# A change to a kernel

A Trainium2 kernel in raw Bass. Each change is traced through the code before it is run; then its result is given, and at the end why.

## The inputs

From the reference program:

~~~python
D_MODEL = 1024
BATCH = 1
SEQ = 256
DEPTH = 2
EXPAND = 2
D_INNER = EXPAND * D_MODEL
N_MEM = 256
EPS = 1e-6
NEG = -1e30
BIG = 1e30
POOL_WINDOWS = (2, 4, 8, 16)
POOL_WIDTH = 3 * D_INNER // 8
POOL_GROUP = POOL_WIDTH // len(POOL_WINDOWS)
RET_HEADS = 4
RET_DK = 128
RET_DV = 192
RET_CHUNK = 128
ROPE_BASE = 10000.0
MEM_HEADS = 4
MEM_DH = 128
MEM_WIDTH = MEM_HEADS * MEM_DH
NSA_HEADS = 12
NSA_KV = 2
NSA_HPG = NSA_HEADS // NSA_KV
NSA_DH = 128
CMP_BLOCK = 32
CMP_STRIDE = 16
CMP_HIDDEN = 256
SLC_BLOCK = 64
SLC_TOPK = 8
WINDOW = 512
NSA_QBLOCK = 32
REL_BUCKETS = 32
REL_MAX_DIST = 128
EVEN_SPLITS = (POOL_WIDTH, RET_HEADS * RET_DK, RET_HEADS * RET_DK, RET_HEADS * RET_DV, MEM_WIDTH, D_INNER)
ODD_SPLITS = (NSA_HEADS * NSA_DH,) + (NSA_KV * NSA_DH,) * 6 + (3 * NSA_HEADS, MEM_WIDTH, D_INNER)
EVEN_COLS = sum(EVEN_SPLITS)
ODD_COLS = sum(ODD_SPLITS)
GRID_W = 64
NA_HEADS = 8
NA_HEAD_DIM = 64
NA_WIN_ROWS = 8
NA_WIN_COLS = 16
MLA_HEADS = 8
MLA_Q_RANK = 384
def setup_inputs(seed=0):
    out = dict(first_inputs(seed))
    for name, value in second_inputs(seed + 1).items():
        if name != "x":
            out[name + "_2"] = value
    return out
def setup_inputs(seed=0):
    import zlib
    import numpy as np
    out = dict(_drawn_inputs(seed))
    spreads = {}
    factors = {'mem_norm_g': 8.0,
     'od_cmp_pe': 3.039,
     'od_cmp_b1': 8.0,
     'norm_mix_2': 7.392,
     'na_rpb_2': 6.171,
     'mla_q_norm_2': 8.0,
     'mla_kv_norm_2': 8.0,
     'norm_moe_2': 3.784,
     'norm_ple_2': 178.154,
     'norm_final_2': 181.211}
    for name, (base, spread) in spreads.items():
        noise = np.random.default_rng([zlib.crc32(name.encode()), seed]).standard_normal(out[name].shape)
        drawn = base * np.exp(spread * noise) if base else spread * noise
        out[name] = __import__('jax').numpy.asarray(drawn.astype(out[name].dtype))
    for name, factor in factors.items():
        out[name] = (out[name] * factor).astype(out[name].dtype)
    return out
~~~

## The kernel

This version passes the check below. Parts that the changes do not touch are left out, as marked.

~~~python
from contextlib import ExitStack
import itertools
import numpy as np
import concourse.bass as bass
from concourse import mybir
ALU = mybir.AluOpType
ACT = mybir.ActivationFunctionType
F32 = mybir.dt.float32
AX = mybir.AxisListType.X
P = 128
T = 256
TT = T // P
D = 1024
KC = D // P
EPS = 1e-6
NEG = -1e30
RING = 12
SLOT = 2048
RH, RDK, RDV = 4, 128, 192
# ... lines 20 to 41 left out
def const_arrays():
    i = np.arange(P)
    cols = [np.eye(P, dtype=np.float32)]
# ... lines 45 to 49 left out
    tok = np.arange(T).reshape(TT, P).T
# ... lines 51 to 86 left out
        self.eng, self.sem, self.base, self.n, self.saved = eng, sem, 0, 0, []
# ... lines 88 to 115 left out
    take = lambda: [fill.pop(0)] if fill else []
# ... lines 117 to 122 left out
def paired(heads, fill):
    fill = list(fill)
    take = lambda: [fill.pop(0)] if fill else []
# ... lines 126 to 133 left out
EVEN = ([("norm", 0), ("normT", 0), ("norm", 1), ("uT", 0)] + proj("e_mk", 0) + [("normT", 1)]
        + proj("e_mk", 1) + proj("e_mv", 0) + [("bias", 0), ("uT", 1)] + proj("e_xq", 0, 1) + proj("e_mv", 1)
        + attention(MH, proj("e_gate", 6, 7) + proj("e_rq", 0, 1) + proj("e_rk", 0))
        + proj("e_rk", 1) + proj("e_za", 2) + proj("e_rv", 0) + [("qkT", i) for i in range(4)] + proj("e_rv", 1, 2)
        + proj("e_za", 1)
        + [("RS", 0)] + proj("e_gate", 3) + [("RS", 1), ("RO", 0)] + proj("e_gate", 4)
        + [("RS", 2), ("RT", 0), ("RO", 1)] + proj("e_gate", 5)
        + [("RS", 3), ("RT", 1), ("RO", 2)] + proj("e_za", 0) + proj("e_gate", 0)
        + [("RT", 2), ("RO", 3)] + proj("e_gate", 1)
        + [("RT", 3)] + proj("e_gate", 2) + proj("pool", 0, 1, 2) + [("out", 0)])
ODD = (proj("o_mk", 0) + [("T1", 2)] + proj("o_mk", 1) + proj("o_mv", 0) + [("uT", 2)] + proj("o_xq", 0, 1) + proj("o_mv", 1)
       + attention(MH, proj("o_gate", 6, 7) + proj("o_kc", 0) + proj("o_vc", 0) + proj("o_ks", 0))
       + proj("o_kw", 0) + [("cmp", 0)] + proj("o_vs", 0) + [("cmpT", 0)] + proj("o_vw", 0) + proj("o_gl", 0)
       + proj("o_q", 0) + [("cmpO", 0)]
       + [("NS", 0)] + proj("o_q", 1)
       + [e for h, f in enumerate([("o_gate", 0), ("o_q", 2), ("o_gate", 1), ("o_q", 3), ("o_gate", 2), ("o_q", 4),
                                   ("o_gate", 3), ("o_q", 5), ("o_gate", 4), ("o_gate", 5), None, None])
# ... lines 151 to 155 left out
_NA.insert(_NA.index(("proj", "ga", 3)), ("latent", 0))
# ... lines 157 to 165 left out
def task_at(l, name, i):
    if l is None:
        k = FIRST_TASKS.index((name, i))
        return k, k % PBANKS, k // PBANKS + 1
    k = LAYER_TASKS.index((name, i))
# ... lines 171 to 177 left out
            2: [(256 * i, P) for i in range(4)]}
OUT_BANK = {0: 4, 1: 0, 2: 4}
OUT_CHUNKS = {0: [12, 14, 6, 8, 10, 0, 2, 4], 1: [12, 14, 0, 2, 4, 6, 8, 10], 2: [0, 2, 4, 6]}
# ... lines 181 to 187 stand in the diff
        name, i = entry[1:]
        n = SHARE.get(name, 1)
        return [(name, i // n)] if i % n == 0 else []
# ... lines 191 to 201 left out
def slots_of(units, start=0):
    at = {}
    for u in units:
        at[u] = start
        start += 1 + (u[0] in SPLIT)
# ... lines 207 to 212 left out
SPLIT_FIRST = [u for u in FIRST_UNITS if u[0] in SPLIT]
HEADS = [("pg", 0), ("pg", 3)]
EARLY = [("nav", 0), ("nav", 1)]
SPLIT_LAYER = [u for u in LAYER_UNITS + PLE_UNITS if u[0] in SPLIT and u not in HEADS]
AHEAD = 3
def with_outs(plan):
    out = []
    for e in plan:
# ... lines 221 to 226 left out
        elif e == ("out", 1):
# ... lines 228 to 230 left out
            k = out.index(("proj", "o_gate", 5))
            out.insert(k + 1, ("outu", 1, 0))
            out.insert(out.index(("NT", NH - 2)) + 1, ("outu", 1, 1))
# ... lines 234 to 238 left out
def with_splits(plan, at):
# ... lines 240 to 246 left out
    for n, k in enumerate(tasks):
        unit = unit_of(plan[k])
        if unit[0] in SPLIT and unit not in HEADS + EARLY:
# ... lines 250 to 254 left out
                where = tasks[m] + 1 if m == n - 1 else tasks[m + 1]
            put.setdefault(where, []).append(("split", *unit))
    out = []
    for k, e in enumerate(plan):
# ... lines 259 to 264 stand in the diff
_tail = ODD_PLAN.index(("proj", "o_gate", 5)) + 1
_w = [("split", "out", 1, i) for i in range(8)]
_g = [("outu", 1, i) for i in range(8)]
# ... lines 268 to 271 left out
_cmp = ODD_PLAN.index(("cmp", 0))
ODD_PLAN_V = ODD_PLAN[:_cmp - 1] + [ODD_PLAN[_cmp], ODD_PLAN[_cmp - 1]] + ODD_PLAN[_cmp + 1:]
assert ODD_PLAN[_cmp - 1][0] == "split"
for _h in range(NH - 1):
    ODD_PLAN_V.insert(ODD_PLAN_V.index(("NS", _h)) + 1, ("NF", _h))
_k = ODD_PLAN_V.index(("NS", NH - 1))
ODD_PLAN_V[_k - 1:_k + 1] = [("NS", NH - 1), _w[2], ("NF", NH - 1)]
ODD_PE = list(ODD)
for _h in range(NH - 1):
    _k = ODD_PE.index(("NT", _h))
# ... lines 282 to 288 left out
_k = LAYER_PLAN.index(("LN", 0)) + 1
LAYER_PLAN[_k:_k] = _late
LAST = (4, 4, 2)
def build(nc, a, out, at):
    ctx = ExitStack()
    with ctx:
        def sem(name):
            return ctx.enter_context(nc.semaphore(name))
        start = (nc.sbuf_base + 31) // 32 * 32
        ring = ctx.enter_context(nc.sbuf_tensor("ring", [P, RING * SLOT], F32))
        WORDS = 28500
# ... lines 300 to 302 left out
        big_r = nc.alloc_sbuf_tensor_at("big_r", [P, WORDS], R32, offset=start + 4 * RING * SLOT)
        banks = [ctx.enter_context(nc.psum_tensor(f"bank{i}", [P, 512], F32)) for i in range(8)]
# ... lines 305 to 308 left out
        def take(words):
            top[0] += words
            assert top[0] <= WORDS, top[0]
            return top[0] - words
        def view(off, rows, *dims, start=0):
            n = int(np.prod(dims))
            v = big[start:start + rows, off:off + n]
            if len(dims) == 1:
                return v
            names = "abcd"[:len(dims)]
            return v.rearrange(f"p ({' '.join(names)}) -> p {' '.join(names)}",
                               **{c: d for c, d in zip(names, dims)})
        def strided(off, rows, *dims):
            return bass.AP(big, off, [[WORDS, rows]] + [list(d) for d in dims])
# ... lines 323 to 326 left out
        uT = view(take(KC * T), P, KC, T)
        take(KC * T)
        uT_r, uTh_r = (big_r[:, v_at:v_at + KC * T].rearrange("p (k t) -> p k t", k=KC)
                       for v_at in (uT_at, uT_at + KC * T))
        ncon = sum(n for _, n in at.values())
# ... lines 332 to 349 left out
        G_r = big_r[:, G_at:G_at + 20 * T].rearrange("p (k t) -> p k t", k=20)
        memx = view(G_at, P, TT, D)
        memT_at = take(KC * T)
        memT = view(memT_at, P, KC, T)
# ... lines 354 to 359 stand in the diff
        xq_at = take(3072)
        e_xq, e_mk, e_mv = (view(xq_at + 1024 * i, P, *d) for i, d in enumerate([(4, T), (4, T), (TT, 512)]))
        pooled = view(xq_at, P, 8, T)
        rr_at = take(2048)
# ... lines 364 to 370 stand in the diff
        gst = take(2 * TT * 6 + 2 * TT * 2 + 8)
        gn6, gn2 = view(gst, P, 2, TT, 6), view(gst + 24, P, 2, TT, 2)
        gnr = view(gst + 32, P, 2, TT)
# ... lines 374 to 377 left out
        o_xq, o_mk, o_mv = (view(qT_at + 1024 * i, P, *d) for i, d in enumerate([(4, T), (4, T), (TT, 512)]))
        ksw = view(memT_at + D, P, 2, NKV, T)
        vsw_at = G_at + 16 * T
# ... lines 381 to 386 stand in the diff
        Xc = view(X_at, P, 2, CB, CPAD)
        hs = view(qT_at + 10 * T, P, 2, T)
        o_P, o_pT = view(X_at, P, 2, TT, T), view(u_at, P, 2, TT, T)
        npT = [u_at + 1024 * i for i in range(2)]
        cz_at = sx_at + 4 * S_W
# ... lines 392 to 395 left out
        assert cz_at + 544 + T <= sx_at + 3072
# ... lines 397 to 399 left out
        yb = view(sx_at, P, TT, D)
        top[0] = memT_at
# ... lines 402 to 437 left out
        grow = view(arena, P, P)
        perow = view(arena + 128, 64, P)
# ... lines 440 to 442 left out
        consts_in, rows_in, table_in = (sem(n) for n in ("consts_in", "rows_in", "table_in"))
# ... lines 444 to 454 left out
        rows_clear, setup_psum, setup_sb = sem("rows_clear"), sem("setup_psum"), sem("setup_sb")
        norm_ss, norm_rstd, u_ready = ([sem(f"{n}_tile{t}") for t in range(TT)] for n in ("norm_ss", "norm_rstd", "u_ready"))
        y_ready, rT_v, rT_s = sem("y_ready"), sem("rawT_vector"), sem("rawT_scalar")
        uT_psum, uT_ready, uTl_ready = sem("uT_psum"), sem("uT_ready"), sem("uT_low")
# ... lines 459 to 468 left out
        r_sc, r_att, r_o, r_var, r_rstd, r_on, r_tp, r_y = (
            sem("ret_" + n) for n in ("scores", "att", "o", "var", "rstd", "on", "oT_psum", "y"))
        pooled_ready = sem("pooled")
# ... lines 472 to 485 left out
                "out", "scattered", "x"))
        ple_pT, ple_pTs = sem("ple_pT_psum"), sem("ple_pT")
        v_step, s_step, g_step = sem("vector_step"), sem("scalar_step"), sem("pool_step")
# ... lines 489 to 494 stand in the diff
        waited = sem("waited")
        def stand(eng):
            eng.sem_inc(waited, 1)
        N1, N2 = len(FIRST_TASKS), len(LAYER_TASKS)
        def done_count(l, k):
            return k + 1 if l is None else N1 + k + 1 + l * N2
        def wait_done(eng, l, name, i):
            eng.wait_ge(proj_done, done_count(l, task_at(l, name, i)[0]))
        def wait_evicted(eng, l, name, i):
            _, b, n = task_at(l, name, i)
# ... lines 505 to 509 left out
        def slot_at(l, unit, second=False):
            if l is None:
# ... lines 512 to 515 left out
        def split_at(l, unit):
            return SPLIT_FIRST.index(unit) if l is None else \
                len(SPLIT_FIRST) + SPLIT_LAYER.index(unit) + l * len(SPLIT_LAYER)
# ... lines 519 to 527 left out
        def g_high(j, c):
            if j == 0:
                off = rqT_at + c * T if c < 8 else rr_at + (c - 8) * T
# ... lines 531 to 534 left out
            return big_r[:, off:off + 2 * T].rearrange("p (k t) -> p k t", k=2)
        def slot_words(s, n, words=ring):
            return words[:, s * SLOT:s * SLOT + n]
        def split_norm(l, j):
            return j - 1 if l is None else 2 + j // 2 + 2 * l
        def att_at(l, h):
            return h if l is None else 2 * MH + h + l * (NAH + MLH)
        def norm_at(l, j):
            return j if l is None else 4 + j + 3 * l
        def normT_at(l, j):
            return j if l is None else 3 + j + 3 * l
        def rows_at(l, j):
            return j if l is None else 3 + j + 2 * l
        def out_at(l, j):
            return j if l is None else 2 + l
        def layer_gains(l):
            return gT[:, GC_L + l * GL:GC_L + (l + 1) * GL]
        G_OF = {"e_gate": lambda i: (P, 2 * i),
                "o_gate": lambda i: (P, 2 * i)}
# ... lines 554 to 556 left out
        def _(sp):
# ... lines 558 to 561 left out
            for l in range(LAYERS):
                r = GC_L + l * GL
                for c, (name, n) in zip((0, 8, 16, 24, 27), (("norm_mix_2", 8), ("norm_moe_2", 8), ("norm_ple_2", 8),
                                                             ("mla_q_norm_2", 3), ("mla_kv_norm_2", 2))):
                    src = bass.AP(a[name].tensor, l * n * P, [[P, n], [1, P]])
                    sp.dma_start(grow[r + c:r + c + n, :], src).then_inc(rows_in, 16)
            w = Ring()
            e_off = dict(e_za=0, e_rq=768, e_rk=1280, e_rv=1792, e_xq=2560, e_gate=3072)
            o_off = dict(o_q=0, o_kc=1536, o_vc=1792, o_ks=2048, o_vs=2304, o_kw=2560, o_vw=2816, o_gl=3072,
                         o_xq=3108, o_gate=3620)
# ... lines 572 to 587 left out
            for unit in FIRST_UNITS:
# ... lines 589 to 608 left out
                if unit == ("o_kc", 0):
                    wait_done(sp, None, "o_mv", 1)
# ... lines 611 to 687 left out
        def _(pe):
            mm = nc.tensor.matmul
            w = Ring()
            class Unit:
                before = 1
                def __init__(s, l=None, split=None, double=False, late=False):
                    s.slot, rnd, _ = w.next()
# ... lines 695 to 698 left out
                    elif split:
                        if split in HEADS:
                            s.low = (heads_low, HEADS.index(split) + 1 + l * len(HEADS))
                        else:
                            s.low = (lo_ready, split_at(l, split) + 1)
                        s.high, rnd, _ = w.next()
# ... lines 705 to 737 left out
            def tr(dst, src):
                rows = src.shape[0]
                return nc.tensor.transpose(dst, src, ident[0:rows, 0:rows])
            def norm_T(l, j):
# ... lines 742 to 747 stand in the diff
                                     u[:, t, k * P:(k + 1) * P])
                    ins.then_inc(uT_psum, 1)
            def half_T(t, half, src):
                for k in range(4):
                    c = (4 * half + k) * P
                    ins = tr(banks[4 + 2 * t + half][:, k * P:(k + 1) * P], src[:, t, c:c + P])
# ... lines 754 to 760 left out
            coming = [None]
            def wait_uT(l, j):
                coming[0] = split_norm(l, j)
            def arrived(k):
                pe.wait_ge(uTl_ready, 2 * KC * coming[0] + KC + k + 1)
                if k == KC - 1:
                    coming[0] = None
            def tile_ready(l, j, t, k):
                pe.wait_ge(uTl_ready, 2 * KC * split_norm(l, j) + KC * t + k + 1)
            def product(dst, terms, start, stop):
                for n, (lhsT, rhs) in enumerate(terms):
                    ins = unit[0].mark(mm(dst, lhsT, rhs, start=start and n == 0, stop=stop and n == len(terms) - 1))
                return ins
            def feat(bank, n, src, k_n, chunks=2, wv=None):
                width = n // chunks
# ... lines 776 to 785 stand in the diff
                            terms = [((unit[0].at(P, k_n, n) if wv is None else wv)[:, k, cols], src[:, k, :])]
                        ins = product(bank[0:width, c * T:(c + 1) * T], terms, k == 0, k == k_n - 1)
                return ins
            def tok(bank, n, src, k_n, wv=None):
# ... lines 790 to 799 stand in the diff
                            terms = [(src[:, k, toks], (unit[0].at(P, k_n, n) if wv is None else wv)[:, k, :])]
                        ins = product(bank[:, t * T:t * T + n], terms, k == 0, k == k_n - 1)
                return ins
# ... lines 803 to 809 left out
            def project(l, name, i):
                k, b, n = task_at(l, name, i)
                if i % SHARE.get(name, 1) == 0:
                    unit[0] = Unit(l, (name, i) if name in SPLIT else None)
# ... lines 814 to 823 stand in the diff
                    ins = feat(bank, 3 * NH, uT, KC, chunks=1)
                elif name == "lat":
                    ins = tok(bank, LATC, uT, KC)
                elif name == "pool":
                    pe.wait_ge(pooled_ready, 3)
                    wv = U.at(P, 6, RDV)
                    for c in range(2):
                        ins = pool_chunk(bank[:, c * T:(c + 1) * T], 2 * i + c, wv)
                elif name == "wq":
# ... lines 833 to 835 left out
                    for kk in range(3):
                        ins = U.mark(mm(bank[:, 0:384], lnq[:, kk, (i % 2) * P:(i % 2 + 1) * P], wv[:, kk, :],
                                        start=kk == 0, stop=kk == 2))
                elif name == "wkv":
                    wv = U.at(P, 2, 512)
                    if i % 3 < 2:
                        for kk in range(2):
                            for hh in range(2):
                                c0 = (2 * (i % 3) + hh) * P
                                ins = U.mark(mm(bank[hh * MLN:(hh + 1) * MLN, 0:T], wv[:, kk, c0:c0 + MLN],
                                                lnkv[:, kk, :], start=kk == 0, stop=kk == 1))
                    else:
                        for t in range(TT):
                            for kk in range(2):
                                vals = wv[:, kk, :].rearrange("p (h s) -> p h s", h=4)[:, :, MLN:MLN + MLV]
                                ins = mm(bank[:, t * T:(t + 1) * T].rearrange("p (h s) -> p h s", h=4),
                                         lnkv[:, kk, t * P:(t + 1) * P], vals, start=kk == 0, stop=kk == 1)
                elif name in ("ya", "yb"):
                    src, h0 = (naT, 0) if name == "ya" else (mlT, NAH)
                    wv = U.at(P, 4, 512)[:, :, (i % 2) * 256:(i % 2 + 1) * 256]
                    for k in range(4):
                        if i == 0:
                            pe.wait_ge(pv_read, att_at(l, h0 + 2 * k + 1) + 1)
                        for c in range(2):
                            ins = U.mark(mm(bank[:, c * T:(c + 1) * T], wv[:, k, c * P:(c + 1) * P], src[:, k, :],
                                            start=k == c == 0, stop=k == 3, skip_group_check=True))
                elif name == "pw":
                    ins = tok(bank, 256, pT, 2, wv=U.at(P, 2, 512)[:, :, (i % 2) * 256:(i % 2 + 1) * 256])
                elif name == "pg":
                    ins = tok(bank, 256, uT, KC)
                else:
                    ins = feat(bank, 256, uT, KC)
                ins.then_inc(proj_done, 1)
            def scores(l, h, i, kind):
                bank = banks[3 + h % 2]
                if not isinstance(i, int) or i >= 2:
# ... lines 872 to 881 left out
                for t in range(TT):
                    if kind in "eo":
                        q, k = (e_xq, e_mk) if kind == "e" else (o_xq, o_mk)
# ... lines 885 to 887 left out
                    ins = mm(bank[:, t * T:(t + 1) * T], q, k, start=True, stop=True)
# ... lines 889 to 969 left out
            def out_proj(l, j):
                if j == 0:
                    pe.wait_ge(r_att, RH)
                    pe.wait_ge(r_on, RH)
                    pe.wait_ge(r_y, RH)
# ... lines 975 to 985 left out
                def tile(U, i, t):
                    rows, c = OUT_ROWS[j][i][1], OUT_CHUNKS[j][i]
                    wl, wh = (slot_words(s_, 2 * D, ring_r)[0:rows].rearrange("p (a b) -> p a b", a=2)
                              for s_ in (U.slot, U.high))
                    toks = slice(t * P, (t + 1) * P)
# ... lines 991 to 1003 left out
                for i in range(n):
# ... lines 1005 to 1008 left out
                    U = Unit(l, ("out", j, i))
# ... lines 1010 to 1044 left out
            def tile_product(bank, c0, U, l, j, t, fresh, chunk_waits):
                lo, hi = U.parts(256)
                toks = slice(t * P, (t + 1) * P)
                dst = bank[:, c0:c0 + 256]
                for k in range(KC):
                    if chunk_waits:
                        tile_ready(l, j, t, k)
                    for x_ in (uTh_r, uT_r):
                        ins = U.mark(mm(dst, x_[:, k, toks], hi[:, k, :], start=fresh and k == 0 and x_ is uTh_r,
                                        stop=False, skip_group_check=True))
                return ins
            def tile_rest(bank, c0, U, t):
                lo, hi = U.parts(256)
                pe.wait_ge(*U.low)
                for k in range(KC):
                    ins = mm(bank[:, c0:c0 + 256], uTh_r[:, k, t * P:(t + 1) * P], lo[:, k, :], start=False,
                             stop=k == KC - 1, skip_group_check=True)
                return ins
            def wait_bank(l, name, i):
                _, b, n = task_at(l, name, i)
# ... lines 1065 to 1087 left out
            def embed_gates(l):
# ... lines 1089 to 1107 left out
                rest(0, 3)
                part(1, 1), rest(1, 1)
                part(1, 2), rest(1, 2)
# ... lines 1111 to 1120 stand in the diff
                for entry in plan:
                    what, h = entry[0], entry[1]
                    if what == "proj":
                        project(None, *entry[1:])
                    elif what == "normT" and h:
# ... lines 1126 to 1131 stand in the diff
                        pe.wait_ge(uT_ready, 6)
                    elif what == "uT":
                        wait_uT(None, h)
                    elif what == "bias":
                        pe.wait_ge(table_in, 32)
                        pe.wait_ge(setup_sb, 2)
                        mm(banks[3][0:NH, :], table, hot, start=True, stop=True).then_inc(setup_psum, 1)
# ... lines 1139 to 1144 left out
                    elif what == "qkT":
                        if h == 0:
                            for nm in ("e_rq", "e_rk"):
# ... lines 1148 to 1152 left out
                        for hh in range(2):
                            for t in range(TT):
                                head = 2 * (h % 2) + hh
                                ins = tr(banks[5 + h % 2][:, hh * T + t * P:hh * T + (t + 1) * P],
                                         rr[:, h // 2, t, head * P:(head + 1) * P])
                        ins.then_inc(qkT_psum, 1)
                    elif what == "RS":
# ... lines 1160 to 1164 left out
                        mm(banks[3 + h % 2][:, 0:T], rkT[:, h, 0:P], rqT[:, h, :], start=True, stop=True)
                        mm(banks[3 + h % 2][:, T:T + P], rkT[:, h, P:T], rqT[:, h, P:T],
                           start=True, stop=True).then_inc(r_sc, 1)
                    elif what == "RO":
                        pe.wait_ge(r_att, h + 1)
                        if h == 0:
                            pe.wait_ge(pv_read, MH)
                            for c in range(3):
                                wait_evicted(pe, None, "e_rv", c)
                        if h >= 1:
                            pe.wait_ge(r_on, h)
                        v = rv[:, :, h * RDV:(h + 1) * RDV]
                        mm(banks[7][:, 0:RDV], att[:, h % 2, 0, 0:P], v[:, 0, :], start=True, stop=True)
                        mm(banks[7][:, T:T + RDV], att[:, h % 2, 0, P:T], v[:, 0, :], start=True, stop=False)
                        mm(banks[7][:, T:T + RDV], att[:, h % 2, 1, P:T], v[:, 1, :],
                           start=False, stop=True).then_inc(r_o, 1)
                    elif what == "RT":
# ... lines 1182 to 1186 left out
                        for n, c in enumerate(RET_CHUNKS[h]):
                            for t in range(TT):
                                ins = tr(banks[5 + h % 2][:, n * T + t * P:n * T + (t + 1) * P],
                                         on[:, t, c * P:(c + 1) * P])
                        ins.then_inc(r_tp, 1)
                    elif what == "cmp":
# ... lines 1193 to 1195 left out
                        for kv in range(2):
                            pe.wait_ge(c_x, kv + 1)
                            for part in range(4):
                                U = Unit()
# ... lines 1200 to 1213 left out
                    elif what == "cmpO":
# ... lines 1215 to 1218 left out
                        U = Unit()
# ... lines 1220 to 1228 left out
                    elif what == "NS":
# ... lines 1230 to 1234 left out
                        if h % 2 == 0:
                            wait_evicted(pe, None, "o_q", h // 2)
# ... lines 1237 to 1253 left out
            for l in range(LAYERS):
# ... lines 1255 to 1351 left out
                def batch(b):
# ... lines 1353 to 1362 left out
                    for q in range(BATCH):
                        m = l * NE + b * BATCH + q
                        for up in range(2):
                            for part in range(2):
# ... lines 1367 to 1369 left out
                                U = Spare(l, 2 * q + up) if spare else Unit(double=True)
# ... lines 1371 to 1390 left out
                        for j in range(4):
                            U = Unit()
# ... lines 1393 to 1412 left out
        def _(act):
            A = nc.scalar.activation
            act.dma_start(big[:, con_at:con_at + ncon], a["consts"]).then_inc(consts_in, 16)
            act.wait_ge(rows_clear, 2)
            def rows(name, r0, n, off, w=P):
                src = bass.AP(a[name].tensor, off, [[w, n], [1, w]])
                act.dma_start(grow[r0:r0 + n, 0:w], src).then_inc(rows_in, 16)
# ... lines 1420 to 1423 left out
            act.dma_start(perow, a["od_cmp_pe"][0].rearrange("v l d -> (v l) d")).then_inc(rows_in, 16)
            def tile_ss(t, src, sums=ss):
                A(u[:, t, :], src, ACT.Square, accum_out=sums[:, t:t + 1]).then_inc(norm_ss[t], 1)
            def tile_scale(l, j, t, src):
                act.wait_ge(norm_rstd[t], norm_at(l, j) + 1)
                A(u[:, t, :], src, ACT.Copy, scale=rstd[:, t:t + 1]).then_inc(u_ready[t], 1)
            def split(l, *unit):
                s0, rnd, _ = slot_at(l, unit)
                s1, _, free = slot_at(l, unit, True)
# ... lines 1433 to 1436 left out
                A(slot_words(s1, n, ring_r)[0:r], slot_words(s0, n)[0:r], ACT.Copy).then_inc(units_in[s1], 16)
            def split_gated(l, j, i):
                c, r = OUT_CHUNKS[j][i], OUT_ROWS[j][i][1]
                if j == 0:
# ... lines 1441 to 1443 left out
                    elif i < 5:
                        if i == 2:
                            act.wait_ge(r_att, RH)
# ... lines 1447 to 1449 left out
                elif j == 1:
                    if i < 2:
                        wait_done(act, None, "o_gate", 5)
# ... lines 1453 to 1457 left out
                A(g_high(j, c)[0:r], G[0:r, c:c + 2, :], ACT.Copy).then_inc(g_hi, 1)
# ... lines 1459 to 1469 left out
            def norm_out(l, j, dst, gains):
                for b in (2, 3):
                    act.wait_ge(uT_psum, 4 * normT_at(l, j) + b + 1)
                    for k in (2 * b, 2 * b + 1):
                        A(dst[:, k, :], banks[4 + b][:, (k % 2) * T:(k % 2 + 1) * T], ACT.Copy,
                          scale=gains[:, k:k + 1]).then_inc(uT_ready, 1)
            def copy(dst, src, s):
                return A(dst, src, ACT.Copy).then_inc(s, 1)
# ... lines 1478 to 1495 left out
            def evacuate(l, name, i):
                bank = bank_of(l, name, i)
                b = bank[:, :].rearrange("p (t c) -> p t c", t=2)
                if name in G_OF:
# ... lines 1500 to 1504 left out
                    A(th[0:r, gi % 2], b[0:r], ACT.Tanh, scale=0.5).then_inc(tanh_ready, 1)
                elif name in COPY:
                    wait_done(act, l, name, i)
                    if name == "e_za":
                        act.wait_ge(rows_clear, 3)
                        if POOL_ORDER.index(i):
                            act.wait_ge(pooled_ready, POOL_ORDER.index(i))
# ... lines 1512 to 1537 left out
                elif name == "pg":
# ... lines 1539 to 1542 left out
                    inc_evicted(A(view(th_at + 512 * (i % 2), P, 512), bank[:, :], ACT.Tanh,
                                  scale=rstd[:, i // 2:i // 2 + 1]), l, name, i)
            def exps(h, i, buf, scale, from_bank):
                act.wait_ge(negmax, i + 1)
                if not isinstance(i, int) or i >= 2:
                    act.wait_ge(pT_psum, i - 1)
                for t in range(TT):
                    src = banks[3 + h % 2][:, t * T:(t + 1) * T] if from_bank else buf[:, h % 2, t, :]
                    A(buf[:, h % 2, t, :], src, ACT.Exp, bias=nbias[:, h % 2, t:t + 1], scale=scale,
                      accum_out=esum[:, h % 2, t:t + 1]).then_inc(exp_done, 1)
            def copy_pT(h, i, dst):
                act.wait_ge(pT_psum, i + 1)
                if not isinstance(i, int) or i >= 2:
                    act.wait_ge(pv_done, i - 1)
                copy(dst[:, h % 2].rearrange("p t c -> p (t c)"), banks[5 + h % 2][:, :], pT_ready)
            NORM = {0: (memx, memT, gT[:, GC_MEM:]), 1: (x, uT, gT[:, GC_EVEN:]), 2: (x, uT, gT[:, GC_ODD:])}
            for j, plan in enumerate((EVEN_PLAN, ODD_PLAN)):
                P_, pT_ = (e_P, e_pT) if j == 0 else (o_P, o_pT)
                for entry in plan:
# ... lines 1562 to 1601 left out
                        act.wait_ge(y_ready, 2)
                        tile_ss(1, yb[:, 1, :])
                    elif what == "split":
# ... lines 1605 to 1610 stand in the diff
                        act.dma_start(scratch, brow).then_inc(biasrow_out, 16)
                        rpb = a["na_rpb_2"]
                        for l in range(LAYERS):
# ... lines 1614 to 1634 left out
                    elif what == "cmpT":
                        act.wait_ge(c_hT, 1)
                        for n in range(4):
                            A(cz[:, n, 0:30], banks[5][:, n * CPAD:n * CPAD + 30], ACT.Identity,
                              bias=gT[:, GC_B1 + n:GC_B1 + n + 1]).then_inc(c_z, 1)
                            act.wait_ge(c_z, 2 * n + 1)
                            A(ct[:, n, 0:30], cz[:, n, 0:30], ACT.Tanh, scale=0.5).then_inc(c_z, 1)
                    elif what == "cmpO":
                        act.wait_ge(c_out, 1)
                        A(kcmp[:, 0:30], banks[7][:, 0:30], ACT.Copy, scale=0.5).then_inc(c_ready, 1)
                        A(vcmp, banks[7][0:NCMP, P:3 * P].rearrange("p (g c) -> p g c", g=2), ACT.Copy,
                          scale=0.5).then_inc(c_ready, 1)
                    elif what == "NS":
                        act.wait_ge(n_max, h + 1)
                        for t in range(TT):
                            base = sx_at + (h % 2) * 2 * S_W + t * S_W
                            for br, (off, n) in enumerate(((2 * T, NCMP), (0, P * (t + 1)), (T, P * (t + 1)))):
                                s_ = view(base + off, P, n)
                                ins = A(s_, s_, ACT.Exp, bias=nnm[:, h % 2, t, br:br + 1],
# ... lines 1654 to 1664 left out
            for l in range(LAYERS):
# ... lines 1666 to 1714 left out
                with act.Fori(0, NE // BATCH) as b:
                    for q in range(BATCH):
                        m = l * NE + b * BATCH + q
                        act.wait_ge(up_done, 2 * m + 1)
                        A(mth, banks[5][:, 0:256], ACT.Tanh, scale=0.5).then_inc(th_ready, 1)
# ... lines 1720 to 1747 left out
        def _(dve):
# ... lines 1749 to 1756 left out
            def norm_cols(l, j, dst, gains):
                for b in (0, 1):
                    dve.wait_ge(uT_psum, 4 * normT_at(l, j) + b + 1)
                    V.tensor_tensor(dst[:, 2 * b:2 * b + 2, :], banks[4 + b][:, :].rearrange("p (k c) -> p k c", k=2),
                                    gains[:, 2 * b:2 * b + 2].unsqueeze(2).broadcast_to([P, 2, T]),
                                    ALU.mult).then_inc(uT_ready, 1)
                dve.wait_ge(uT_ready, 6)
            def tile_parts(l, j, t, gains):
                s_, toks = split_norm(l, j), slice(t * P, (t + 1) * P)
# ... lines 1766 to 1768 left out
                for k in range(KC):
                    if k == 4:
                        dve.wait_ge(uTh_ready, 8 * s_ + 4 * t + 4)
                    V.scalar_tensor_tensor(
                        out=uT_r[:, k, toks], in0=banks[4 + 2 * t + k // 4][:, (k % 4) * P:(k % 4 + 1) * P],
                        scalar=gains[:, k:k + 1], in1=uTh_r[:, k, toks].bitcast(F32), op0=ALU.mult,
                        op1=ALU.subtract).then_inc(uTl_ready, 1)
# ... lines 1776 to 1792 left out
            def split(l, *unit):
                s0, _, _ = slot_at(l, unit)
                s1, rnd, _ = slot_at(l, unit, True)
                dve.wait_ge(units_in[s1], 16 * rnd)
                n, r = words_of(*unit), rows_of_unit(unit)
                V.tensor_tensor(slot_words(s0, n, ring_r)[0:r], slot_words(s0, n)[0:r],
                                slot_words(s1, n, ring_r).bitcast(F32)[0:r], ALU.subtract).then_inc(lo_ready, 1)
            def split_gated(l, j, i):
                c, r = OUT_CHUNKS[j][i], OUT_ROWS[j][i][1]
                dve.wait_ge(g_hi, g_at(l, j, i) + 1)
                V.tensor_tensor(G_r[0:r, c:c + 2, :], G[0:r, c:c + 2, :], g_high(j, c).bitcast(F32)[0:r],
                                ALU.subtract).then_inc(g_split, 1)
# ... lines 1805 to 1816 left out
            def evacuate_task(l, name, i):
# ... lines 1818 to 1840 left out
                elif name == "pool":
                    wait_done(dve, l, name, i)
                    if i == 0:
                        wait_evicted(dve, None, "e_gate", 2)
# ... lines 1845 to 1873 left out
                elif name == "pg":
# ... lines 1875 to 1877 left out
                    t, cols, th_ = i // 2, slice(512 * (i % 2), 512 * (i % 2 + 1)), view(th_at + 512 * (i % 2), P, 512)
                    steps.link(V.scalar_tensor_tensor(out=th_, in0=th_, scalar=1.0, in1=pwb[:, t, cols], op0=ALU.add,
                                                      op1=ALU.mult))
                    V.scalar_tensor_tensor(out=x[:, t, cols], in0=th_, scalar=0.5, in1=x[:, t, cols],
# ... lines 1882 to 1897 left out
            NORM = {0: (memx, memT, gT[:, GC_MEM:]), 1: (x, uT, gT[:, GC_EVEN:]), 2: (x, uT, gT[:, GC_ODD:])}
            for j, plan in enumerate((EVEN_PLAN, ODD_PLAN_V)):
                for entry in plan:
# ... lines 1901 to 1903 left out
                    elif what == "norm":
# ... lines 1905 to 1909 left out
                        if h == 0:
                            dve.wait_ge(setup_psum, 1)
# ... lines 1912 to 1919 left out
                    elif what == "T1":
                        tile_parts(None, h, 1, NORM[h][2])
                    elif what == "split":
# ... lines 1923 to 1928 stand in the diff
                        dve.wait_ge(setup_sb, 3)
                    elif what == "S":
                        smax(h, h + MH * j, P ** -0.5)
                        recip(h, h + MH * j)
                    elif what == "V":
                        dve.wait_ge(pv_done, h + MH * j + 1)
                        wait_evicted(dve, None, *(("e_gate", 6 + h // 2) if j == 0 else ("o_gate", 6 + h // 2)))
# ... lines 1936 to 1938 left out
                    elif what == "RS":
# ... lines 1940 to 1942 left out
                        if h >= 2:
                            dve.wait_ge(r_o, h - 1)
# ... lines 1945 to 1949 left out
                    elif what == "RO":
                        dve.wait_ge(r_o, h + 1)
                        for t in range(TT):
                            steps.link(V.bn_stats(gn6[:, h % 2, t, :], banks[7][:, t * T:t * T + RDV]))
# ... lines 1954 to 1957 left out
                        for t in range(TT):
                            ins = V.tensor_scalar(on[:, t, h * RDV:(h + 1) * RDV], banks[7][:, t * T:t * T + RDV],
                                                  gn2[:, h % 2, t, 0:1], gnr[:, h % 2, t:t + 1],
                                                  ALU.subtract, ALU.mult)
# ... lines 1962 to 1964 left out
                    elif what == "RT":
                        dve.wait_ge(r_tp, h + 1)
                        c, n = RET_CHUNKS[h][0], len(RET_CHUNKS[h])
                        wait_evicted(dve, None, "e_gate", 3 + (c + n - 1) // 2)
# ... lines 1969 to 1971 left out
                    elif what == "cmp":
                        dve.wait_ge(pT_psum, 2 * MH)
                        for kv in range(2):
                            wait_evicted(dve, None, ("o_kc", "o_vc")[kv], 0)
                            steps.link(V.memset(Xc[:, kv, :, NKV * NCMP:], 0.0))
                            for g in range(NKV):
                                ins = V.tensor_tensor(
                                    Xc[:, kv, :, g * NCMP:(g + 1) * NCMP],
                                    strided(sx_at + (kv * NKV + g) * T, P, (1, CB), (CS, NCMP)),
# ... lines 1981 to 2028 left out
                    elif what == "NV":
                        dve.wait_ge(n_pv, h + 1)
                        wait_evicted(dve, None, "o_gate", h // 2)
# ... lines 2032 to 2204 left out
                else:
                    store_rows(1)
        @block.gpsimd
# ... lines 2208 to 2213 stand in the diff
            pool.wait_ge(consts_in, 16)
            neghalf = con("neghalf")
            def tile_norm(l, j, t):
# ... lines 2217 to 2238 left out
            def split(l, name, i):
                s0, _, _ = slot_at(l, (name, i))
                s1, rnd, _ = slot_at(l, (name, i), True)
                pool.wait_ge(units_in[s1], 16 * rnd)
                n = words_of(name, i)
                g.tensor_tensor(slot_words(s0, n, ring_r), slot_words(s0, n), slot_words(s1, n, ring_r).bitcast(F32),
                                ALU.subtract).then_inc(heads_low, 1)
# ... lines 2246 to 2249 left out
            for j, plan in enumerate((EVEN, ODD)):
                for entry in plan:
# ... lines 2252 to 2265 left out
                    elif entry[1:2] == ("e_za",):
                        i = entry[2]
                        wait_evicted(pool, None, "e_za", i)
# ... lines 2269 to 2295 left out
                        last.then_inc(pooled_ready, 1)
                        pool.wait_ge(pooled_ready, POOL_ORDER.index(i) + 1)
# ... lines 2298 to 2361 left out
~~~

## The check

Each version is built for the chip and then run in the instruction-level simulator with its race detector on. The run must end, and the outputs must be finite and agree with the reference within bounds. A version can fail by a data race, a semaphore race, a deadlock, NaN or inf, wrong values, a read of memory that it has not written, or a refusal by the build. The simulator fills memory that was never written with NaN and refuses most reads of bytes that still belong to an earlier tile.

## Change 1, to the kernel above

~~~diff
--- before.py
+++ after.py
@@ -181,7 +181,7 @@
 POOL_ORDER = (2, 1, 0)
 RET_CHUNKS = [(0,), (1, 2), (3,), (4, 5)]
 SHARE = {"pool": 3, "wq": 2, "wkv": 3, "ya": 2, "yb": 2, "pw": 2}
-SPLIT = {"e_xq", "e_gate", "e_rq", "e_rk", "e_rv", "e_za", "o_xq", "o_gate", "o_q", "o_kc", "o_vc", "o_ks", "o_vs",
+SPLIT = {"e_mv", "o_mk", "o_mv", "e_xq", "e_gate", "e_rq", "e_rk", "e_rv", "e_za", "o_xq", "o_gate", "o_q", "o_kc", "o_vc", "o_ks", "o_vs",
          "o_kw", "o_vw", "o_gl", "naq", "nak", "nav", "lat", "ga", "gb", "pg", "out"}
 def units_of(entry):
     if entry[0] == "proj":
@@ -259,6 +259,8 @@
         out += put.get(k, []) + [e]
     return out
 _FIRST = with_splits(EVEN + ODD, FIRST_AT)
+_FIRST.insert(_FIRST.index(("split", "e_mv", 0)), ("memory", 0))
+_FIRST.insert(_FIRST.index(("split", "o_mk", 0)) + 1, ("memory", 1))
 _cut = _FIRST.index(("out", 0)) + 1
 EVEN_PLAN, ODD_PLAN = _FIRST[:_cut], _FIRST[_cut:]
 ODD_PLAN[-1:-1] = [("split", *EARLY[0])]
@@ -354,6 +356,7 @@
         finalg = view(memT_at, P, D)
         lastg = view(G_at, P, D)
         arena = top[0]
+        memT_r = big_r[:, memT_at:memT_at + KC * T].rearrange("p (k t) -> p k t", k=KC)
         rqT_at = take(2048)
         rqT, rkT = view(rqT_at, P, RH, T), view(rqT_at + 1024, P, RH, T)
         e_P, e_pT = view(rqT_at, P, 2, TT, T), view(rqT_at + 1024, P, 2, TT, T)
@@ -364,7 +367,9 @@
         rr = view(rr_at, P, 2, TT, 512)
         att = view(rr_at, P, 2, TT, T)
         on = view(u_at, P, TT, RH * RDV)
-        rv = view(take(TT * RH * RDV), P, TT, RH * RDV)
+        rv_at = take(TT * RH * RDV)
+        rv = view(rv_at, P, TT, RH * RDV)
+        memory_e = [big_r[:, o:o + KC * T].rearrange("p (k t) -> p k t", k=KC) for o in (rqT_at, rr_at)]
         z_at = take(2 * 2 * (PAD + T))
         zb = [view(z, P, 2, PAD + T) for z in (z_at, xq_at + 2048, z_at + 2 * (PAD + T))]
         decay = view(take(RH * T), P, RH, T)
@@ -381,6 +386,7 @@
         vsw = view(vsw_at, P, 2, TT, NKV * P)
         biasT_at = take(NH * BIASW)
         sx_at = take(3072)
+        memory_o = [big_r[:, sx_at:sx_at + KC * T].rearrange("p (k t) -> p k t", k=KC), memT_r]
         S_W = 528
         kvc = view(sx_at, P, 2, NKV, T)
         X_at = sx_at + 2 * NKV * T
@@ -489,6 +495,8 @@
         onehot_ready = sem("moe_onehot")
         x_ple = sem("x_embedded")
         y_out, stored = sem("y_out"), sem("stored")
+        mem_high, mem_low = sem("memory_high"), sem("memory_low")
+        warm_clear = sem("warm_clear")
         def done(eng, ins, s, n):
             ins.then_inc(s, 1)
             eng.wait_ge(s, n)
@@ -742,6 +750,10 @@
                 for t in range(TT):
                     pe.wait_ge(u_ready[t], rows_at(l, j) + 1)
                 for b in range(4):
+                    if b == 3:
+                        pe.wait_ge(rows_in, 16 * 15)
+                        tr(banks[3][:, 0:P], grow)
+                        tr(banks[3][:, P:P + 64], perow).then_inc(setup_psum, 1)
                     for k in range(2 * b, 2 * b + 2):
                         for t in range(TT):
                             ins = tr(banks[4 + b][:, (k % 2) * T + t * P:(k % 2) * T + (t + 1) * P],
@@ -776,10 +788,11 @@
                 for c in range(chunks):
                     cols = slice(c * width, (c + 1) * width)
                     for k in range(k_n):
-                        if src is uT:
+                        if src is uT or isinstance(src, list):
                             lo, hi = unit[0].parts(n)
-                            wh, wl, xh, xl = hi[:, k, cols], lo[:, k, cols], uTh_r[:, k, :], uT_r[:, k, :]
-                            if coming[0] is not None:
+                            rh, rl = (uTh_r, uT_r) if src is uT else src
+                            wh, wl, xh, xl = hi[:, k, cols], lo[:, k, cols], rh[:, k, :], rl[:, k, :]
+                            if src is uT and coming[0] is not None:
                                 arrived(k)
                             terms = [(wh, xh), (wh, xl), (wl, xh)]
                         else:
@@ -790,10 +803,11 @@
                 for t in range(TT):
                     toks = slice(t * P, (t + 1) * P)
                     for k in range(k_n):
-                        if src is uT:
+                        if src is uT or isinstance(src, list):
                             lo, hi = unit[0].parts(n)
-                            wh, wl, xh, xl = hi[:, k, :], lo[:, k, :], uTh_r[:, k, toks], uT_r[:, k, toks]
-                            if coming[0] is not None:
+                            rh, rl = (uTh_r, uT_r) if src is uT else src
+                            wh, wl, xh, xl = hi[:, k, :], lo[:, k, :], rh[:, k, toks], rl[:, k, toks]
+                            if src is uT and coming[0] is not None:
                                 arrived(k)
                             terms = [(xh, wh), (xl, wh), (xh, wl)]
                         else:
@@ -814,10 +828,14 @@
                 if not isinstance(n, int) or n > 1:
                     pe.wait_ge(evict[b], n - 1)
                 bank, U = banks[b], unit[0]
-                if name in ("e_mk", "o_mk"):
+                if name == "e_mk":
                     ins = feat(bank, 256, memT, KC)
+                elif name == "o_mk":
+                    pe.wait_ge(mem_low, 2)
+                    ins = feat(bank, 256, memory_o, KC)
                 elif name in ("e_mv", "o_mv"):
-                    ins = tok(bank, 256, memT, KC)
+                    pe.wait_ge(mem_low, 1 if name == "e_mv" else 2)
+                    ins = tok(bank, 256, memory_e if name == "e_mv" else memory_o, KC)
                 elif name in ("e_rq", "e_rk", "e_rv", "o_vs", "o_vw", "nav"):
                     ins = tok(bank, 256, uT, KC)
                 elif name == "o_gl":
@@ -1111,10 +1129,12 @@
                 if l + 1 < LAYERS:
                     rows_T(l + 1, 0, 0)
                 part(1, 3), rest(1, 3)
+            def warm(n):
+                for _ in range(n):
+                    mm(banks[7][:, 0:T], view(rv_at, P, P), view(rv_at + P, P, T), start=True, stop=True)
+            pe.wait_ge(warm_clear, 1)
+            warm(14)
             pe.wait_ge(consts_in, 16)
-            pe.wait_ge(rows_in, 16 * 15)
-            tr(banks[3][:, 0:P], grow)
-            tr(banks[3][:, P:P + 64], perow).then_inc(setup_psum, 1)
             for j, plan in enumerate((EVEN, ODD_PE)):
                 kind = "eo"[j]
                 P_, _ = (e_P, e_pT) if j == 0 else (o_P, o_pT)
@@ -1126,6 +1146,7 @@
                         rows_T(None, h, 0), rows_T(None, h, 1)
                     elif what == "normT":
                         norm_T(None, h)
+                        warm(4)
                     elif what == "T1":
                         rows_T(None, h, 1)
                     elif what == "uT" and h == 0:
@@ -1605,6 +1626,13 @@
                         split(None if entry[1:] not in EARLY else 0, *entry[1:])
                     elif what == "outu":
                         split_gated(None, *entry[1:])
+                    elif what == "memory":
+                        if h == 0:
+                            act.wait_ge(uT_ready, 6)
+                        else:
+                            act.wait_ge(r_o, RH)
+                            act.wait_ge(pooled_ready, 3)
+                        A((memory_e, memory_o)[h][0], memT, ACT.Copy).then_inc(mem_high, 1)
                     elif what == "bias":
                         act.dma_start(decay.rearrange("p h t -> p (h t)"), a["decay"]).then_inc(decay_in, 16)
                         act.wait_ge(setup_sb, 3)
@@ -1923,6 +1951,10 @@
                         split(None if entry[1:] not in EARLY else 0, *entry[1:])
                     elif what == "outu":
                         split_gated(None, *entry[1:])
+                    elif what == "memory":
+                        dve.wait_ge(mem_high, h + 1)
+                        hi_, lo_ = (memory_e, memory_o)[h]
+                        V.tensor_tensor(lo_, memT, hi_.bitcast(F32), ALU.subtract).then_inc(mem_low, 1)
                     elif what == "bias":
                         dve.wait_ge(setup_psum, 2)
                         V.tensor_copy(brow, banks[3][0:NH, :]).then_inc(setup_sb, 1)
@@ -2208,6 +2240,7 @@
         def _(pool):
             g = nc.gpsimd
             steps = Steps(pool, g_step)
+            g.memset(view(rv_at, P, P + T), 0.0).then_inc(warm_clear, 1)
             g.memset(grow, 0.0).then_inc(rows_clear, 1)
             g.memset(table, 1.0).then_inc(rows_clear, 1)
             g.memset(view(z_at, P, 4, PAD + T)[:, :, 0:PAD], 0.0).then_inc(rows_clear, 1)
~~~

### Trace

1. The hunks in order.
- `SPLIT` gains e_mv, o_mk and o_mv, so each such unit takes two ring slots and a split entry.
- `_FIRST` gains `("memory", 0)` and `("memory", 1)`.
- `memT_r` is a fp32r alias of memT.
- `rv_at` is named. `memory_e` lies on rqT_at and rr_at.
- `memory_o` lies on sx_at and memT_at.
- New semaphores: mem_high, mem_low, warm_clear.
- `norm_T` now holds the grow and perow transposes into bank 3, at b == 3.
- `feat` and `tok` accept a list source.
- `project` waits on mem_low.
- PE gains `warm(n)`, which writes `banks[7][:, 0:T]`: 14 times at the start, 4 times after `norm_T`. The early grow transposes are removed.
- ACT and DVE gain "memory" branches.
- Pool gains a memset of P+T words at rv_at.

2. Who writes the warm operands? `g.memset(view(rv_at, P, P + T), 0.0).then_inc(warm_clear, 1)` writes 384 words on 128 partitions. The matmul reads `view(rv_at, P, P)` (128 words) and `view(rv_at + P, P, T)` (256 words), 384 in total. rv_at spans TT*RH*RDV = 1536 words, so this is in bounds. `pe.wait_ge(warm_clear, 1)` precedes the first warm. Both operands are fp32 in SBUF, and the output is 256 fp32 columns in one bank with start=True. The operands are legal. The e_rv evictions into rv come after the e_rv projections, which follow warm in PE program order and signal through proj_done. The operands are therefore covered.

3. Do the first 14 warms disturb bank 7? They are the first PE instructions. The next visible writer of bank 7 is norm_T with b = 3, on the same engine. The Trainium skill's TensorE page says that matmuls start and complete in program order. No other engine has a reason to read bank 7 before uT_psum is raised. This use is ordered.

4. The grow move: grow is `view(arena, P, P)` and perow is at arena + 128. `arena = top[0]` stands directly before `rqT_at = take(2048)`, so grow shares its bytes with memory_e[0]. Can the ACT write of memory_e[0] hit an unread grow? ACT waits `uT_ready, 6`. That count is made of two DVE increments (b = 0, 1) and four ACT increments (b = 2, 3, two k each). The last two need uT_psum >= 4, raised by the b = 3 transposes, which follow `tr(banks[3][:, 0:P], grow)` and the perow transpose on PE. The reads have ended by then.

5. Can the move deadlock? DVE waits `setup_psum, 1` in its "norm" 0 entry, and setup_psum now comes only after u_ready of both tiles. u_ready is incremented by ACT's `tile_scale` for tile 0 and by DVE's for tile 1, and both need norm_rstd; Pool has a `tile_norm`. Whether DVE owes any part of norm_rstd after its setup_psum wait is in lines left out. The printed lines show no cycle.

6. norm_T for memory, b by b. With normT_at(None, 0) = 0, PE does:
- b = 0: transposes into bank 4, uT_psum = 1.
- b = 1: bank 5, uT_psum = 2.
- b = 2: bank 6, uT_psum = 3.
- b = 3: grow and perow into bank 3, then k = 6 into `banks[7][:, 0:256]`, k = 7 into `banks[7][:, 256:512]`, uT_psum = 4.

The function ends with `ins.then_inc(uT_psum, 1)`. The next printed line is `def half_T`, so there is no trailing wait.

7. Who reads bank 7? ACT's `norm_out` runs `for b in (2, 3)`. At b = 3 it waits for `uT_psum >= 4` and reads `banks[4 + b][:, (k % 2) * T:(k % 2 + 1) * T]`: k = 6 reads `banks[7][:, 0:256]`, k = 7 reads `banks[7][:, 256:512]`. Each read increments uT_ready.

8. What stands between that and the new warm? The PE branch is `norm_T(None, h)` followed by `warm(4)`. EVEN has `("normT", 0)`, and `and h` sends only h = 1 to rows_T, so h = 0 takes this branch. The first warm issues `mm(banks[7][:, 0:T], ...)` with start=True and no wait. The nearest PE wait on the readers is `pe.wait_ge(uT_ready, 6)` in the "uT" h == 0 branch, which comes after ("norm", 1) in the plan and therefore after all four warms.

9. Could another relation order the ACT reads before the warm? The warm's only earlier waits are warm_clear, consts_in, rows_in and u_ready. u_ready precedes the transposes, so it cannot stand for evacuation of their output. ACT's read needs uT_psum = 4, which is raised immediately before the warm. The read is after the transpose, and nothing places the warm after the read. The four matmuls write zeros into exactly the columns that k = 6 has to read. Even the k = 7 read shares the bank and all four quadrants with a PE write; the PSUM page calls such overlap a PSUM_COLLISION. A race is therefore present on any schedule, since no edge exists.

10. Remaining places, briefly. memory_e low at rr_at is 2048 words, and `rr_at = take(2048)` matches. PE reads it for e_mv only after `mem_low, 1`. e_P shares rqT_at, but exps waits negmax, which comes from scores that PE issues after e_mv 1, so that reuse is ordered. The attention entries raise no further issue here.

11. memory 1: ACT copies memT to sx_at after `r_o, RH` and `pooled_ready, 3`. DVE then subtracts in place into memT_r after mem_high 2. PE waits `mem_low, 2` for o_mk and o_mv. e_mk reads the fp32 memT earlier on PE, and r_o = 4 comes after it in PE order, so the in-place rewrite is safe against e_mk. DVE's own e_mv low pass reads memT earlier on the same engine, and PE waits for mem_low 1 before e_mv, which is well before r_o.

12. feat and tok with a list: `src is uT` is false, so `arrived` is skipped and the pair (rh, rl) is (high, low). The terms are high by high and both cross terms, consistent with the split. The ring placement of the new split units depends partly on omitted lines; nothing printed contradicts it.

13. Weighing: the certain finding is the unordered write of bank 7 by `warm(4)` against ACT's read of k = 6 in the memory normalisation. It comes near the very start. Zeroed memT columns, giving wrong values, would be its consequence, but the race detector should report the conflict first. A startup deadlock from the moved setup_psum is only possible, in unseen lines. The forecast is a data race on PSUM bank 7.

Verdict before the run: it fails with a data race (chance of passing: 4 in 100).

### Result

The version failed with a data race.

~~~text
PsumBankConflict: PSUM bank conflict (core 0): Activation READ(bank7) and the earlier PE WRITE(bank7) both use PSUM bank 7, partitions 0-31, and nothing orders them: the earlier instruction is PE instruction #36 and engine Activation is only synchronized with PE instructions through #32.
Prior Instruction I-1007 :  PE Matmult out=[dt.float32@bank7_set:[[512, 128], [1, 256]]] in=[dt.float32@big_set+24836:[[28500, 128], [1, 256]], dt.float32@big_set+24708:[[28500, 128], [1, 128]]] start_tensor_calc=True stop_tensor_calc=True tile_size=(128, 128) tile_position=(0, 0) 
Current Instruction I-9831 : ACT Activation wait:S[uT_psum]>=4 out=[dt.float32@big_set+17028:[[28500, 128], [1, 256]]] in=[dt.float32@bank7_set:[[512, 128], [1, 256]], 0, dt.float32@big_set+9103:[[28500, 128], [1, 1]], 0] func=ActivationFunctionType.Copy  update:S[uT_ready]++1
~~~

## Trying a fix

Steps 7 to 9 found this fault. PE instruction #36, I-1007, is a `warm(4)` matmul into bank 7. ACT's k = 6 read, I-9831, waits only for `uT_psum` >= 4, which covers PE through #32. The warm output needs a bank that nobody still reads.

~~~diff
--- before.py
+++ after.py
@@ -1132,5 +1132,5 @@
             def warm(n):
                 for _ in range(n):
-                    mm(banks[7][:, 0:T], view(rv_at, P, P), view(rv_at + P, P, T), start=True, stop=True)
+                    mm(banks[0][:, 0:T], view(rv_at, P, P), view(rv_at + P, P, T), start=True, stop=True)
             pe.wait_ge(warm_clear, 1)
             warm(14)
~~~

Both printed calls of `warm` come before the first projection, while `norm_T` fills banks 4 to 7 and bank 3 holds the `grow` transposes. No printed reader uses bank 0 that early, and the first projection follows in PE order and starts its group afresh. No semaphore count or space total moves. The remaining risk is a hidden second fault: `memory_e[0]` starts at `arena`, where left-out setup tables may still be live, and the new ring splits are partly unseen. Chance of passing: 77 in 100.

The patched version passed the check.

The run confirms that moving the `warm` output to `banks[0]` clears the reported conflict and that no second fault follows in the simulator; the patched version was not run on a chip. The patch cures the fault and adds no wait. Both calls keep their matmul counts, so nothing of the change is given up. That nothing else uses bank 0 at that time rests partly on left-out lines and on this pass. The forecast's doubt about setup tables at `arena` rested on left-out lines.

## Why change 1 failed

The rule comes from the message and the PSUM page of the Trainium skill: accesses of two engines to one bank and quadrant must be ordered. Before the change, no printed PE write to bank 7 stood between `norm_T` and `pe.wait_ge(uT_ready, 6)`, so that wait protected ACT's reads.

A chip would be harmed (not run): the PSUM page says overlapping accesses raise `PSUM_COLLISION` and can return wrong read data, and a warm that lands before the read leaves zeros in place of k = 6.

The trace in hindsight. The trace's forecast was right. Step 8 decided it, with step 9 excluding any other edge; both hold.

Step 5 left a deadlock through the moved `setup_psum` open because of omitted lines; the patched version keeps that move, and its pass settles the doubt for the simulator. Step 11 checked the older readers of memT, but not who last used the bytes at sx_at before ACT writes them; no step closes that, and the patched version keeps that write and passes. Step 12 rested on omitted lines for ring placement, which is also kept there.

To carry over. When dummy warm-up matmuls are added after a group that signals a reader, check that no other engine may still be reading the PSUM bank and quadrants they write, or make them wait until it has finished: the producer's semaphore lets the reader start but holds back no later PE write.
